# A change to a kernel

A Trainium2 kernel in raw Bass. Each change is traced through the code before it is run; then its result is given, and at the end why.

## The inputs

From the reference program:

~~~python
D_MODEL = 1024
BATCH = 1
SEQ = 256
DEPTH = 2
GRID_W = 64
CTX_LEN = 256
EPS = 1e-6
ROPE_THETA = 10000.0
Q_BLOCK = 128
D_MIX = D_MODEL
DA_HEADS = 4
DA_QK = 32
DA_V = 2 * DA_QK
DA_WIDTH = DA_HEADS * DA_V
DA_IN = 2 * DA_HEADS * 2 * DA_QK + DA_HEADS * DA_V
SSD_HEADS = 8
SSD_P = 64
SSD_INNER = SSD_HEADS * SSD_P
SSD_GROUPS = 2
SSD_STATE = 64
SSD_CONV = 3
SSD_CHUNK = 128
SSD_CONV_DIM = SSD_INNER + 2 * SSD_GROUPS * SSD_STATE
SSD_IN = SSD_INNER + SSD_CONV_DIM + 2 * SSD_HEADS
MLA_HEADS = 4
MLA_Q_RANK = 256
MLA_KV_RANK = 128
MLA_NOPE = 64
MLA_ROPE = 32
MLA_V = 64
MLA_WIDTH = MLA_HEADS * MLA_V
MLA_IN = MLA_Q_RANK + MLA_KV_RANK + MLA_ROPE
MLA_SCALE = (MLA_NOPE + MLA_ROPE) ** -0.5
IN_WIDTH = DA_IN + SSD_IN + MLA_IN
N_EXPERTS = 16
N_GROUPS = 4
TOP_K = 2
D_EXPERT = 512
kernel_name = 'hybrid_dit_diffattn_ssd_mla_moe'
~~~

The reference program's inputs, by name, type and shape:

~~~text
x: float32 [1, 256, 1024]
c: float32 [1, 1024]
ctx: float32 [1, 256, 1024]
c_ctx: float32 [1024]
norm_mix_g: float32 [2, 1024]
norm_ffn_g: float32 [2, 1024]
w_mod: float32 [2, 1024, 6144]
b_mod: float32 [2, 6144]
w_in: float32 [2, 1024, 2480]
w_out: float32 [2, 1024, 1024]
da_lambda: float32 [2, 4, 32]
da_subln_g: float32 [2, 64]
ssd_conv_w: float32 [2, 3, 768]
ssd_conv_b: float32 [2, 768]
ssd_dt_bias: float32 [2, 2, 8]
ssd_a_log: float32 [2, 2, 8]
ssd_d: float32 [2, 8]
ssd_norm_g: float32 [2, 512]
mla_q_norm_g: float32 [2, 256]
mla_kv_norm_g: float32 [2, 128]
mla_w_uq: float32 [2, 256, 384]
mla_w_ukv: float32 [2, 128, 512]
router_w: float32 [1024, 16]
router_bias: float32 [16]
exp_w_gate: float32 [2, 16, 1024, 512]
exp_w_up: float32 [2, 16, 1024, 512]
exp_w_down: float32 [2, 16, 512, 1024]
final_norm_g: float32 [1024]
~~~

## The kernel

This version passes the check below. Parts that the changes do not touch are left out, as marked.

~~~python
import math
from contextlib import ExitStack
import numpy as np
import concourse.bass as bass
from concourse import mybir
ALU = mybir.AluOpType
ACT = mybir.ActivationFunctionType
F32 = mybir.dt.float32
I32 = mybir.dt.int32
BF16 = mybir.dt.bfloat16
AX = mybir.AxisListType
P = 128
DM = 1024
KT = DM // P
# ... lines 15 to 39 left out
HALF = DM // 2
# ... lines 41 to 45 left out
ROWS = 6144
ZERO_DMAS = 4
# ... lines 48 to 51 left out
def shape_constants():
    c = np.zeros((P, NCONST), np.float32)
# ... lines 54 to 94 left out
    per, rest = divmod(len(light), len(heavy))
    order = list(range(FIXED))
# ... lines 97 to 124 left out
def hybrid_dit_kernel(nc, consts, x, c, ctx, c_ctx, norm_mix_g, norm_ffn_g, w_mod, b_mod, w_in, w_out, da_lambda,
# ... lines 126 to 128 left out
    with ExitStack() as stack:
        def sb(name, *shape, dtype=F32):
            return stack.enter_context(nc.sbuf_tensor(name, list(shape), dtype))
        sems = {}
        def S(name, layer=None):
            key = name if layer is None else f"{name}_{layer}"
            if key not in sems:
                sems[key] = stack.enter_context(nc.semaphore(key))
            return sems[key]
# ... lines 138 to 145 left out
        ring = sb("ring", P, RING, SLOT)
# ... lines 147 to 158 left out
        zeros = sb("zeros", P, 256)
# ... lines 160 to 163 left out
        order = sb("order", P, NE, dtype=I32)
# ... lines 165 to 200 left out
        y_tok = take(TT * DM, 0).rearrange("p (t n) -> p t n", n=DM)
# ... lines 202 to 213 left out
        y_tok2 = take(TT * DM, SLOT).rearrange("p (t n) -> p t n", n=DM)
# ... lines 215 to 217 left out
        vecrows = take(DEPTH * P, 2 * TT * DM).rearrange("p (l n) -> p l n", l=DEPTH)
        tok = y_tok
        squares = take(KT * T, 0).rearrange("p (k t) -> p k t", t=T)
        slots = nc.dram_tensor("slots", (ROWS, DM), F32, kind="Internal").ap()
# ... lines 222 to 229 left out
        after = [("in", 1, n, 0) for n in ("x", "bcv", "dtm", "qk", "z")] + [("out", 1, n, 0) for n in range(2)]
        ring_at = {}
        def place_chunks(keys, at):
            for key in keys:
                if key[0] == "out" and key[2] == 0:
                    at += (2 - at) % RING
                ring_at[key] = at
# ... lines 237 to 284 left out
        def _(pe):
            def wait_chunk(key):
                i = ring_at[key]
# ... lines 288 to 358 left out
            def free_chunk(key, name):
                released[ring_at[key]] = (filled, entry[name] + 1)
# ... lines 361 to 623 left out
            def experts(l):
# ... lines 625 to 628 left out
                with pe.Fori(0, n_more + 1) as p:
# ... lines 630 to 656 left out
                    def project_down(b):
# ... lines 658 to 661 left out
                        w = downs[o % PAIRS].rearrange("p (f n) -> p f n", n=DM)
# ... lines 663 to 752 left out
        def _(dve):
# ... lines 754 to 767 left out
            def modulation(part):
# ... lines 769 to 776 left out
                tt(mod[:, l, 16 * g:16 * g + 16, :].rearrange("p (j s) c -> p j s c", s=4),
                   ps[:, MOD_BANK, :].rearrange("p (s j r) -> p j s r", s=4, j=4)[:, :, :, 0:2],
                   vec[:, l, 16 * g:16 * g + 16].rearrange("p (j s) -> p j s", s=4).unsqueeze(3)
                   .to_broadcast([P, 4, 4, 2]), ALU.add).then_inc(S("mod_placed"), 1)
                dve.wait_ge(S("mod_placed"), group + 1)
                if g != 1:
                    n, at_v = (0, V_GMIX) if g == 0 else (1, V_GFFN)
                    scale = mod[:, l, 8:16, :] if g == 0 else mod[:, l, 32:40, :]
                    stt(gain[:, l, n, :, :], scale, 1.0,
                        vec[:, l, at_v:at_v + KT].unsqueeze(2).to_broadcast([P, KT, 2]), ALU.add,
# ... lines 787 to 831 left out
            def take_steps(l):
# ... lines 833 to 835 left out
                emptied(tt(sc[:, 0, :].rearrange("p (d t h) -> p d t h", d=2, t=TT), bank,
                           bcast[:, l, B_DTB:B_DTB + 16].rearrange("p (d h) -> p d h", d=2).unsqueeze(2)
                           .to_broadcast([P, 2, TT, SSD_H]), ALU.add))
# ... lines 839 to 843 left out
            def latents_mean(l):
                c0 = P * FIRST_T[l]
                bank = claim(f"cqms{l}")
                emptied(ts(r_lat[:, 0, c0:T], bank[:, 0:T - c0], DM / QR, EPS, ALU.mult, ALU.add))
                bank = claim(f"ckvms{l}")
                emptied(ts(r_lat[:, 1, :], bank, DM / KVR, EPS, ALU.mult, ALU.add))
# ... lines 850 to 871 left out
            def rotate(l):
# ... lines 873 to 883 left out
                v.tensor_copy(km[NOPE:HD, 1:4, :], km[NOPE:HD, 0:1, :].to_broadcast([ROPE, 3, T])).then_inc(
# ... lines 885 to 890 left out
            def steps_end(l):
# ... lines 892 to 900 left out
                link(stt(sc[:, 2, 0:32].rearrange("p (t h) -> p t h", t=TT),
                         sc[:, 1, 0:32].rearrange("p (t h) -> p t h", t=TT), -1.0,
                         sc[:, 7, 0:8].unsqueeze(1).to_broadcast([P, TT, SSD_H]), ALU.mult, ALU.mult))
                stt(sc[:, 2, 32:64].rearrange("p (t h) -> p t h", t=TT),
                    sc[:, 1, 32:64].rearrange("p (t h) -> p t h", t=TT), -1.0,
                    sc[:, 7, 8:16].unsqueeze(1).to_broadcast([P, TT, SSD_H]), ALU.mult,
# ... lines 907 to 916 left out
            def scan_states(l):
# ... lines 918 to 923 left out
                for n, (d, t, nxt) in enumerate(state_steps(l)):
                    bank = claim(f"state{l}{n}")
                    for g in range(2):
                        r = slice(64 * g, 64 * g + 64)
                        dec = sc[r, 4, 32 * d + 8 * t + 4 * g:32 * d + 8 * t + 4 * g + 4]
                        last = tt(state[r, d, nxt, :].rearrange("p (h n) -> p h n", n=64),
                                  state[r, d, t, :].rearrange("p (h n) -> p h n", n=64),
                                  dec.unsqueeze(2).to_broadcast([64, 4, 64]), ALU.mult)
# ... lines 932 to 937 left out
            def scan_tiles(l):
                first = FIRST_T[l]
                for i, t in enumerate(range(first, TT)):
# ... lines 941 to 962 left out
                    for d, dst in ((1, y_two), (0, y_acc)):
                        last = tt(dst.rearrange("p (g h n) -> p g h n", g=2, h=4),
                                  ps[:, 5:7, 256 * d:256 * d + 256].rearrange("p g (h n) -> p g h n", h=4),
                                  sc[:, 3, 32 * d + 8 * t:32 * d + 8 * t + 8].rearrange("p (g h) -> p g h", g=2)
                                  .unsqueeze(3).to_broadcast([P, 2, 4, SSD_P]), ALU.mult)
# ... lines 968 to 1026 left out
            def take_out(l, g):
# ... lines 1028 to 1031 left out
                if kind == "ml":
                    tt(ob, bank, stats[:, 3, DA_H * g:DA_H * g + 4, 0:1].to_broadcast([P, DA_H, DA_V]),
# ... lines 1034 to 1039 left out
            def norm_out(l, g):
                kind, t, _, _ = attention_units(l)[DA_H * g]
                if kind == "da":
                    ob = o_sb[:, 0, :].rearrange("p (h n) -> p h n", n=DA_V)
                    dve.wait_ge(S("o_rstd"), units0 // 8 * l + t - FIRST_T[l] + 1)
                    tt(ob, ob, small[:, 12:16].unsqueeze(2).to_broadcast([P, DA_H, DA_V]),
# ... lines 1046 to 1096 left out
            def router(l):
                f = FIRST_T[l]
                lg, aff, sel, pair, w1, w2, w3, oh1, oh2, sm, key, msk = (rt[:, s, f:TT, :] for s in range(12))
# ... lines 1100 to 1110 left out
                link(tt(sel, aff, bcast[:, l, B_RB:B_RB + NE].unsqueeze(1).to_broadcast([P, n, NE]), ALU.add))
# ... lines 1112 to 1124 left out
                link(tt(gk, gs, gb.to_broadcast([P, n, 4]), ALU.is_equal))
                link(tt(gk, gk, cst[:, C_PG:C_PG + NG].unsqueeze(1).to_broadcast([P, n, 4]), ALU.mult))
                link(v.tensor_reduce(gb, gk, AX.X, ALU.max))
                link(tt(gk, gk, gb.to_broadcast([P, n, 4]), ALU.is_equal))
                for t in range(n):
                    last = v.tensor_copy(g4(msk)[:, t], gk[:, t, :].unsqueeze(2).to_broadcast([P, NG, 4]))
# ... lines 1131 to 1134 left out
                for oh in (oh1, oh2):
                    link(v.tensor_reduce(w3[:, :, 0:1], sm, AX.X, ALU.max))
                    link(tt(key, sm, w3[:, :, 0:1].to_broadcast([P, n, NE]), ALU.is_equal))
                    link(tt(key, key, cst[:, C_PE:C_PE + NE].unsqueeze(1).to_broadcast([P, n, NE]), ALU.mult))
                    link(v.tensor_reduce(w3[:, :, 0:1], key, AX.X, ALU.max))
                    link(tt(oh, key, w3[:, :, 0:1].to_broadcast([P, n, NE]), ALU.is_equal))
# ... lines 1141 to 1143 left out
                link(tt(key, oh1, aff, ALU.mult))
                link(tt(msk, oh2, aff, ALU.mult))
                link(v.tensor_reduce(gates[:, f:TT, 0:1], key, AX.X, ALU.add))
# ... lines 1147 to 1152 left out
                link(tt(pairs_of, full.unsqueeze(1).to_broadcast([P, NE, NE]),
                        full.unsqueeze(2).to_broadcast([P, NE, NE]), ALU.is_gt))
                link(v.tensor_reduce(rk, pairs_of, AX.X, ALU.add))
                link(stt(row, rk, 8.0, rk, ALU.min, ALU.add))
                link(stt(w1, row.unsqueeze(1).to_broadcast([P, n, NE]), 256.0, ps_pl, ALU.mult, ALU.add))
                link(tt(key, oh1, w1, ALU.mult))
                link(tt(msk, oh2, w1, ALU.mult))
                link(v.tensor_reduce(slot_sum[:, f:TT, 0:1], key, AX.X, ALU.add))
# ... lines 1161 to 1163 left out
                link(tt(pairs_of, rk.unsqueeze(1).to_broadcast([P, NE, NE]),
                        iota.unsqueeze(2).to_broadcast([P, NE, NE]), ALU.is_equal))
                link(tt(pairs_of, pairs_of, iota.unsqueeze(1).to_broadcast([P, NE, NE]), ALU.mult))
# ... lines 1167 to 1178 left out
                tt(gates[:, f:TT, :], gates[:, f:TT, :], w3[:, :, 0:1].to_broadcast([P, n, 2]),
# ... lines 1180 to 1202 left out
            v.memset(zeros[:, :], 0.0).then_inc(S("zeros_ready"), 1)
            v.memset(ones[:, :], 1.0).then_inc(S("ones_ready"), 1)
            v.memset(ones_mean[:, :], 1.0 / DM).then_inc(S("ones_ready"), 1)
# ... lines 1206 to 1257 left out
        def _(act):
# ... lines 1259 to 1367 left out
            def experts(l):
# ... lines 1369 to 1385 left out
                with act.Fori(0, n_more + 1) as p:
# ... lines 1387 to 1389 left out
                    def load_x(b):
                        act.wait_ge(S("x_turned", l), p * nb + (b + 1))
                        for half in range(2):
                            act.dma_start(x_blk[BLOCK * half:BLOCK * half + BLOCK, b % X_BUFFERS, :],
                                          slots[block_rows(b), HALF * half:HALF * half + HALF]).then_inc(
# ... lines 1395 to 1407 left out
                    def store_y(b):
                        act.wait_ge(S("y_ready", l), p * nb + (b + 3))
                        for half in range(2):
                            act.dma_start(slots[block_rows(b), HALF * half:HALF * half + HALF],
# ... lines 1412 to 1466 left out
        def _(pool):
            g = nc.gpsimd
            def hb(ap):
                return ap.unsqueeze(2).to_broadcast([P, SSD_H, SSD_P])
            def xs(t):
                return xbc[:, 0:4, P * t:P * t + P].rearrange("p m (a n) -> p m a n", a=2)
            def xb(ap):
                return ap.rearrange("p (m a) -> p m a", a=2).unsqueeze(3).to_broadcast([P, 4, 2, SSD_P])
            def experts(l):
                pool.wait_ge(S("zeros_stored"), 16 * ZERO_DMAS)
                pool.wait_ge(S("ut_taken"), ut_count(l, TT - 1, 1) + 1)
                pool.wait_ge(S("slots_ready"), l + 1)
                for t in range(FIRST_T[l], TT):
                    for k in range(2):
                        g.indirect_dma_start(slots, bass.IndirectOffsetOnAxis(ap=slot_ids[:, t, k:k + 1], axis=0),
                                             u_tok[:, t, :], None, bounds_check=ROWS - 1,
                                             oob_is_err=False).then_inc(S("scattered", l), 16)
                pool.wait_ge(S("all_stored", l), 1)
                for t in range(FIRST_T[l], TT):
                    for k, dst in enumerate((y_tok, y_tok2)):
                        g.indirect_dma_start(dst[:, t, :], None, slots,
                                             bass.IndirectOffsetOnAxis(ap=slot_ids[:, t, k:k + 1], axis=0),
                                             bounds_check=ROWS - 1, oob_is_err=False).then_inc(S(f"y_back{t}", l), 16)
# ... lines 1490 to 1494 left out
            for l in range(DEPTH):
# ... lines 1496 to 1503 left out
                for i, t in enumerate(range(first, TT)):
                    for d in range(2):
                        if i:
                            pool.wait_ge(S("y_summed", l), i)
                        g.tensor_tensor(ew[:, d, :, :], tri[d].unsqueeze(1).to_broadcast([P, SSD_H, P]),
                                        sc[:, 2, 32 * d + 8 * t:32 * d + 8 * t + 8].unsqueeze(2).to_broadcast(
# ... lines 1510 to 1515 left out
                    if i:
                        pool.wait_ge(S("y_gated", l), i)
                    g.tensor_tensor(y_skip.rearrange("p (m a n) -> p m a n", m=4, a=2), xs(t),
                                    xb(bcast[:, l, B_D:B_D + 8]), ALU.mult).then_inc(S("skip_ready", l), 1)
                    pool.wait_ge(evacuated, entry[f"cb{l}{t}1"] + 1)
                    for d in range(2):
                        pool.wait_ge(S("decay_exp", l), 2 * i + d + 1)
                        for gg in range(2):
                            part = ew[:, d, 4 * gg:4 * gg + 4, :]
                            last = g.tensor_tensor(part, part, gm[:, d, gg, :].unsqueeze(1).to_broadcast([P, 4, P]),
                                                   ALU.mult)
                        last.then_inc(S("w_ready", l), 1)
                experts(l)
        @block.sync
        def _(sp):
            held = {}
            def chunk_source(key):
                kind, l, n, k = key
                if kind == "mod":
                    return [(2 * 2048, w_mod[l].rearrange("(k p) n -> p k n", p=P)[:, 2 * k:2 * k + 2,
                                                                                 2048 * n:2048 * n + 2048], 0, 2048)]
                w = w_in[l].rearrange("(k p) n -> p k n", p=P)
                if kind == "out":
                    return [(SLOT, w_out[l].rearrange("(k p) n -> p k n", p=P)[:, :, 512 * n:512 * n + 512], 0, 512)]
                if n == "bcv":
                    return [(SLOT, w[:, :, COL_BC:COL_BC + 256], 0, 512), (SLOT, w[:, :, COL_V:COL_V + 256], 256, 512)]
                col, width = IN_COLS[n]
                return [(KT * width, w[:, :, col:col + width], 0, width)]
            def load(i, key):
                if i % RING in held:
                    sp.wait_ge(*held[i % RING])
                held[i % RING] = released[i]
                for total, src, a, row in chunk_source(key):
                    dst = ring[:, i % RING, 0:total].rearrange("p (k n) -> p k n", n=row)[:, :, a:a + src.shape[2]]
                    sp.dma_start(dst, src).then_inc(landed_sem(i), 16)
            def experts(l):
                nb = len(expert_blocks(l))
                gate = exp_w_gate[l].rearrange("e (p k) n -> p e (k n)", k=KT)
                up = exp_w_up[l].rearrange("e (p k) n -> p e (k n)", k=KT)
                down = exp_w_down[l].rearrange("e (h p j) n -> p e h (j n)", h=2, j=2)
                passes_left = nc.sync.alloc_register(f"passes_left_{l}")
                with sp.Fori(0, passes_left) as p:
                    def free_place(o):
                        return blocks_through(l, o - PAIRS) + nb if o >= PAIRS else blocks_through(l, last_of_pair(o))
                    def load_gate_up(o, e):
                        sp.wait_ge(S("gu_done", l), p * nb + free_place(o))
                        for i, w in enumerate((gate, up)):
                            sp.dma_start(pairs_gu[o % PAIRS][:, i:i + 1, :],
                                         w[:, bass.ds(e, 1), :]).then_inc(S(f"gu_landed{o % PAIRS}", l), 16)
                    def load_down(o, e):
                        sp.wait_ge(S("down_done", l), p * nb + free_place(o))
                        sp.dma_start(downs[o % PAIRS].rearrange("p (o h n) -> p o h n", o=1, h=2),
                                     down[:, bass.ds(e, 1), :, :]).then_inc(S(f"down_landed{o % PAIRS}", l), 16)
                    for slot in (0, 1):
                        sp.wait_ge(*held[slot])
                    load_gate_up(0, 0)
                    sp.wait_ge(S("o_placed"), (units0 * l + len(attention_units(l))) // DA_H)
                    load_down(0, 0)
                    for slot in (2, 3):
                        sp.wait_ge(*held[slot])
                    load_gate_up(1, 1)
                    sp.wait_ge(S("order_ready"), l + 1)
                    sp.wait_ge(S("passes_ready"), l + 1)
                    sp.wait_ge(S("scattered", l), 32 * (TT - FIRST_T[l]))
                    sp.wait_ge(S("x_landed1", l), 32)
                    nc.sync.reg_load(passes_left, passes[0:1, l:l + 1])
                    nc.sync.reg_add(passes_left, passes_left, 1)
                    load_down(1, 1)
                    for o, r in list(enumerate(rank_order(l)))[FIXED:]:
                        e = nc.sync.value_load(order[0:1, r:r + 1], min_val=0, max_val=NE - 1)
                        load_gate_up(o, e)
                        load_down(o, e)
                n_more = nc.sync.value_load(passes[0:1, l:l + 1], min_val=0, max_val=TT - 1)
                for slot in range(RING):
                    done = blocks_through(l, last_of_pair(slot // 2))
                    held[slot] = (S("gu_done", l), n_more * nb + (nb + done))
            def load_tokens(t):
                tokens = (ctx if t < 2 else x).rearrange("b (t p) n -> p (b t) n", p=P)
                sp.dma_start(tok[:, t, :], tokens[:, t % 2, :]).then_inc(S("tokens_landed", t), 16)
            sp.dma_start(ident, consts[:, 0:P]).then_inc(S("cond_landed"), 16)
# ... lines 1596 to 1612 stand in the diff
            experts(1)
            for t in (2, 3):
                for half in range(2):
                    sp.wait_ge(evacuated, entry[f"out{t}{half}"] + 1)
                    sp.dma_start(out.rearrange("b (t p) n -> p (b t) n", p=P)[:, t - 2, 512 * half:512 * half + 512],
                                 tok[:, t, 512 * half:512 * half + 512]).then_inc(S("out_stored"), 16)
            sp.wait_ge(S("out_stored"), 64)
_INS = ["x", "c", "ctx", "c_ctx", "norm_mix_g", "norm_ffn_g", "w_mod", "b_mod", "w_in", "w_out", "da_lambda",
        "da_subln_g", "ssd_conv_w", "ssd_conv_b", "ssd_dt_bias", "ssd_a_log", "ssd_d", "ssd_norm_g", "mla_q_norm_g",
        "mla_kv_norm_g", "mla_w_uq", "mla_w_ukv", "router_w", "router_bias", "exp_w_gate", "exp_w_up", "exp_w_down",
        "final_norm_g"]
def kernel(**inputs):
    import concourse.bacc as bacc
    from concourse.bass_utils import run_bass_kernel_spmd as run
    nc = bacc.Bacc("TRN2", target_bir_lowering=False, num_devices=1)
    arrays = {"in_constants": shape_constants()}
    args = [nc.dram_tensor("in_constants", (P, NCONST), F32, kind="ExternalInput").ap()]
    for name in _INS:
        a = np.ascontiguousarray(inputs[name])
        arrays[f"in_{name}"] = a
        args.append(nc.dram_tensor(f"in_{name}", a.shape, mybir.dt.from_np(a.dtype), kind="ExternalInput").ap())
    args.append(nc.dram_tensor("out_0", (1, NLAT, DM), F32, kind="ExternalOutput").ap())
    hybrid_dit_kernel(nc, *args)
    r = run(nc, [arrays], core_ids=[0])
    return r.results[0]["out_0"]
~~~

## The check

Each version is built for the chip and then run in the instruction-level simulator with its race detector on. The run must end, and the outputs must be finite and agree with the reference within bounds. A version can fail by a data race, a semaphore race, a deadlock, NaN or inf, wrong values, a read of memory that it has not written, or a refusal by the build. The simulator fills memory that was never written with NaN and refuses most reads of bytes that still belong to an earlier tile.

## Change 1, to the kernel above

~~~diff
--- before.py
+++ after.py
@@ -1596,17 +1596,16 @@
             for dst, src in cond_loads:
                 sp.dma_start(dst, src).then_inc(S("cond_landed"), 16)
             for key in chunks:
-                if key == ("in", 0, "z", 0):
-                    sp.wait_ge(S("zeros_ready"), 1)
-                    for k in range(ZERO_DMAS):
-                        n = ROWS * DM // (P * ZERO_DMAS * 256)
-                        sp.dma_start(slots.rearrange("(z p r) n -> z p (r n)", z=ZERO_DMAS, p=P)[k].rearrange(
-                            "p (r n) -> p r n", n=256), zeros[:, :].unsqueeze(1).to_broadcast([P, n, 256])).then_inc(
-                            S("zeros_stored"), 16)
                 load(ring_at[key], key)
                 if ring_at[key] < 2:
                     for t in range(2):
                         load_tokens(2 * ring_at[key] + t)
+                sp.wait_ge(S("zeros_ready"), 1)
+                for k in range(ZERO_DMAS):
+                    n = ROWS * DM // (P * ZERO_DMAS * 256)
+                    sp.dma_start(slots.rearrange("(z p r) n -> z p (r n)", z=ZERO_DMAS, p=P)[k].rearrange(
+                        "p (r n) -> p r n", n=256), zeros[:, :].unsqueeze(1).to_broadcast([P, n, 256])).then_inc(
+                        S("zeros_stored"), 16)
             experts(0)
             for key in after:
                 load(ring_at[key], key)
~~~

### Trace

1. The diff, in its order.
   - Removed from the `for key in chunks` loop: the guard `if key == ("in", 0, "z", 0):` and its body. That body was one wait on `zeros_ready` and ZERO_DMAS = 4 DMAs from SBUF `zeros` into DRAM `slots`, each adding 16 to `zeros_stored`.
   - Kept: `load(ring_at[key], key)` and the `load_tokens` pair for ring positions 0 and 1.
   - Added after them, indented as `load(...)` is: the same wait and the same four DMAs, with no guard. Touched: DRAM `slots`, SBUF `zeros`, semaphores `zeros_ready` and `zeros_stored`. No ring slot, PSUM bank or index constant changes.

2. Where does the added block stand? Its `sp.wait_ge(S("zeros_ready"), 1)` has the indentation of `load(ring_at[key], key)`, so it is the body of `for key in chunks`, not code after the loop. The guard let it run on one trip; now it runs on every trip. The definition of `chunks` is left out. It has more than one key all the same: `load_tokens(2 * ring_at[key] + t)` has to run for positions 0 and 1 to bring tokens 0 to 3, and the key `("in", 0, "z", 0)` was named in it. `chunk_source` also has "mod" keys with `k` and `n`. The trip count N is at least 2.

3. Shapes of one DMA. n = 6144 * 1024 // (128 * 4 * 256) = 6291456 // 131072 = 48. The destination view `(z p r) n -> z p (r n)` with z = 4, p = 128 gives r = 12, so 12 * 1024 = 12288 elements per p, which equals 48 * 256. The source is `zeros` [128, 256] unsqueezed and broadcast to [128, 48, 256]. The shapes agree. Only the source repeats elements, which the Trainium skill allows for a DMA source. Each DMA writes 128 * 12288 * 4 = 6291456 bytes, and the four of one trip write disjoint quarters of `slots`, 25165824 bytes together.

4. Can the first `zeros_ready` wait block for ever, since it now comes after the first chunk rather than before "z"? The increment is `v.memset(zeros[:, :], 0.0).then_inc(S("zeros_ready"), 1)` on the Vector queue. It stands directly before the `ones` memsets in the printed text, but what that queue does earlier in its body is left out. Nothing printed makes the memset depend on a second chunk. The wait is for 1 and the semaphore is raised once, so later trips pass at once. No cycle shows in the printed lines.

5. Trip 0, run by hand. SP loads the chunk, loads tokens 0 and 1, waits for `zeros_ready`, then issues Z0..Z3. Z0 writes rows 0 to 1535 of `slots`, Z1 rows 1536 to 3071, Z2 rows 3072 to 4607, Z3 rows 4608 to 6143. On completion `zeros_stored` reaches 64.

6. Trip 1. SP runs `load` for ring position 1. Its only possible wait is `sp.wait_ge(*held[i % RING])`, taken when the ring slot is already in `held`. `held` starts as `{}`, and slots 0 to 3 are all named in `experts`, so position 1 is not there yet. Tokens 2 and 3 follow without a wait. The `zeros_ready` wait is already met. SP then issues Z4..Z7, where Z4 writes rows 0 to 1535, the same bytes as Z0.

7. Is Z4 ordered behind Z0? Nothing in steps 5 and 6 waits on `zeros_stored`; its only printed wait is in the GpSimd queue's `experts`. Both DMAs are issued from SP, so the queue might seem to order them. The Trainium skill's DMA page says otherwise: two DMAs through the same engine are not ordered, a later descriptor's completion does not show that an earlier one has finished writing, and only the completion semaphore gives order. Z0 moves 6 MiB, some 15 microseconds at the fabric rate that page gives, and three more of its size are ahead of Z4. Two writes of one DRAM range are therefore unordered. Both carry zeros, so the bytes come out equal, but the access pair is still a race.

8. A middle trip with a ring reuse: `sp.wait_ge(*held[i % RING])` waits for the release of an old chunk by its reader. That tells of the ring bytes and does not order a trip's zero stores behind those of the trip before, so step 7 holds on every trip.

9. The consumer. GpSimd does `pool.wait_ge(S("zeros_stored"), 16 * ZERO_DMAS)`, that is 64, and after two other waits scatters `u_tok` into `slots`. Before the change the total of `zeros_stored` was exactly 64, so the wait meant that every zero store had landed. Now the total is 64 * N. The value 64 is reached with at most one full set landed, and with several sets in flight it can be reached by a mixture of increments from Z0..Z7.

10. Do `ut_taken` and `slots_ready` restore the order? They report ScalarE work on token tiles and Vector work on slot ids. For the last chunk in the loop SP issues the load first and the zero stores after it, and the engines that use that chunk wait for its landing, not for the zero stores. So the last set is ordered with neither wait, and a late zero store can cover a scattered row. Such a row would feed zeros to the expert and the gather would bring a wrong result.

11. Does SP itself hold that off in its `experts(0)`? It waits on `scattered`, `order_ready` and others, none of which is `zeros_stored`. The scatters are on another queue. This second pair, zero store against scatter, is also open.

12. Remaining places. `zeros` is only read by these DMAs after its memset, so the repeats add no hazard there. The semaphore's upper limit is not stated in the Trainium skill. The extra traffic, 25 MB per chunk, delays weight loads, but these have their own semaphores, so delay alone breaks no load.

13. Weighing. The first fault met is the pair Z0 and Z4 in trip 1: same rows of `slots`, both writes, no wait between, on every schedule. The scatter against the late zero stores is a second race over the same tensor, later in time and able to change values. The wait for 64 is too low for the new total, also met later, on GpSimd. The forecast is a data race on DRAM `slots`, with a semaphore race the nearest alternative.

Verdict before the run: it fails with a data race (chance of passing: 4 in 100).

### Result

The version failed with a data race.

~~~text
RaceCondition: Single-core race (core 0)
WRITE(slots) without proper synchronization with prior op WRITE(slots) that updates zeros_stored to 16, but this WRITE only waited on zeros_stored >= 0. Both are SDMA packets (numbered per (queue, engine) ring, over the whole run, in the order their producers registered them): prior is packets on HWDGE queue of SP (qSPDynamicHW) engines 0,1,2,3,4,5,6,7,8,9,10,11,12,13,14,15 (#6 on engine 0); current is packets on HWDGE queue of SP (qSPDynamicHW) engines 0,1,2,3,4,5,6,7,8,9,10,11,12,13,14,15 (#13 on engine 0): same ring (engine 0), but no packet from #6 up to (not including) #13 carries DMB or  [cut]
Prior Instruction I-8776 :  SP DMACopy wait:S[zeros_ready]>=1 out=[dt.float32@slots_set:[[256, 6144], [1, 1], [1, 256]]] in=[dt.float32@zeros_set:[[256, 128], [0, 48], [1, 256]]] queue=qSPDynamicHW mode=Copy oob_is_err=True cce_op=AluOpType.bypass single_packet=False ant_dge_precooked=False  update:S[zeros_stored]+=16
Current Instruction I-8784 :  SP DMACopy wait:S[zeros_ready]>=1 out=[dt.float32@slots_set:[[256, 6144], [1, 1], [1, 256]]] in=[dt.float32@zeros_set:[[256, 128], [0, 48], [1, 256]]] queue=qSPDynamicHW mode=Copy oob_is_err=True cce_op=AluOpType.bypass single_packet=False ant_dge_precooked=False  update:S[zeros_stored]+=16
~~~

## Trying a fix

Step 7 found this fault: prior #6 and current #13 are trip 0's and a later trip's first store of `slots`, the later having waited only on `zeros_stored` >= 0. The message is cut. The repair must issue the four stores once; after the loop keeps them unguarded and behind the loads.

~~~diff
--- before.py
+++ after.py
@@ -1601,10 +1601,10 @@
                     for t in range(2):
                         load_tokens(2 * ring_at[key] + t)
-                sp.wait_ge(S("zeros_ready"), 1)
-                for k in range(ZERO_DMAS):
-                    n = ROWS * DM // (P * ZERO_DMAS * 256)
-                    sp.dma_start(slots.rearrange("(z p r) n -> z p (r n)", z=ZERO_DMAS, p=P)[k].rearrange(
-                        "p (r n) -> p r n", n=256), zeros[:, :].unsqueeze(1).to_broadcast([P, n, 256])).then_inc(
-                        S("zeros_stored"), 16)
+            sp.wait_ge(S("zeros_ready"), 1)
+            for k in range(ZERO_DMAS):
+                n = ROWS * DM // (P * ZERO_DMAS * 256)
+                sp.dma_start(slots.rearrange("(z p r) n -> z p (r n)", z=ZERO_DMAS, p=P)[k].rearrange(
+                    "p (r n) -> p r n", n=256), zeros[:, :].unsqueeze(1).to_broadcast([P, n, 256])).then_inc(
+                    S("zeros_stored"), 16)
             experts(0)
             for key in after:
~~~

Four stores now write disjoint quarters of `slots`, and `zeros_stored` totals 64, so the GpSimd wait for 16 * ZERO_DMAS counts every one before the first scatter. The stores precede `experts(0)` on SP, so its wait on `scattered` closes no cycle. The remaining risk is a left-out line that relied on the earlier place or rewrites `zeros`; none is printed, so a pass is very likely. Chance of passing: 94 in 100.

The patched version passed the check.

The run confirms that one fill after the loop passes; the patched version was not run on a chip. The patch cures the fault and adds no wait. It gives up the repetition in each trip, and the fill no longer starts between chunk loads: SP issues it only after the last load of the `chunks` loop. Issuing the stores once is not the only possible repair, as the try's "must" has it: a wait on `zeros_stored` before each later fill, with the GpSimd wait raised to the new total, would order them too; that was not run. No other printed place repeats the slip.

## Why change 1 failed

The rule that decides the case is on the Trainium skill's DMA page: one queue does not order two DMAs, and the order a kernel author has is a wait on the completion semaphore. Before the change, `if key == ("in", 0, "z", 0):` let the fill run once, so no two stores shared rows and 64 was the whole of `zeros_stored`.

On a chip the reported pair writes zeros over zeros, harmless in itself. The last trip's stores are also unordered with the GpSimd scatter, because 64 of a larger total does not show that every store has landed; one landing late would erase scattered rows. Whether timing allows that is not run.

The trace in hindsight. The forecast before the first run was right. Step 7 decided it, and it holds. Steps 2, 5 and 6 infer the loop's order from `chunks`, which is left out; the distance of seven packets fits them if the chunk load between the two fills is one DMA. Step 4's question of a block on `zeros_ready` rested partly on left-out Vector lines; the run reached the second fill, which settles it. The second faults of steps 9 to 11, the surplus increments and the scatter against late zero stores, were not reported; the patched version has neither, since it issues four stores for a total of 64.

To carry over. When a once-only block in a loop loses its guard, rerun it for two trips: check whether its DMAs rewrite the same bytes without a wait on their own completion semaphore, and whether every increment beyond a consumer's fixed wait value is ordered after that wait or after the increments that it counts. Check also that the consumer's accesses are ordered with the surplus DMAs themselves.
